# A change to a kernel

A Trainium2 kernel in raw Bass. Each change is traced through the code before it is run; then its result is given, and at the end why.

## The inputs

From the reference program:

~~~python
D_MODEL = 1024
BATCH = 1
SEQ = 256
DEPTH = 1
N_MEM = 256
D_MIX = D_MODEL
DN_HEADS = 4
DN_HEAD_DIM = 128
DN_WIDTH = DN_HEADS * DN_HEAD_DIM
CONV_WIDTH = 4
CHUNK = 64
S5_WIDTH = D_MIX - DN_WIDTH
S5_CH_PER_GROUP = 16
S5_GROUPS = S5_WIDTH // S5_CH_PER_GROUP
S5_STATE = 64
X_HEADS = 4
X_HEAD_DIM = D_MODEL // X_HEADS
D_FF = -(-8 * D_MODEL // (3 * 256)) * 256
EPS = 1e-6
OFF_Q = 0
OFF_K = OFF_Q + DN_WIDTH
OFF_V = OFF_K + DN_WIDTH
OFF_Z = OFF_V + DN_WIDTH
OFF_A = OFF_Z + DN_WIDTH
OFF_B = OFF_A + DN_HEADS
OFF_U = OFF_B + DN_HEADS
D_IN = OFF_U + S5_WIDTH
DEPTH_2 = 2
HEAD_DIM = 64
N_HEADS = D_MODEL // HEAD_DIM
N_SB_HEADS = N_HEADS // 2
N_MOBA_HEADS = N_HEADS - N_SB_HEADS
N_FOX_HEADS = N_HEADS
Q_BLOCK = 128
MOBA_BLOCK = 256
MOBA_TOPK = 3
ROPE_THETA = 10000.0
MEM_LEN = 256
XA_HEADS = 4
XA_HEAD_DIM = 64
XA_DIM = XA_HEADS * XA_HEAD_DIM
D_FF_2 = 2816
CONV_WIDTH_2 = 3
RMS_EPS = 1e-6
NEG_INF = -1e9
N_EVEN = (DEPTH_2 + 1) // 2
N_ODD = DEPTH_2 // 2
def setup_inputs(seed=0):
    out = dict(first_inputs(seed))
    for name, value in second_inputs(seed + 1).items():
        if name != "x":
            out[name + "_2"] = value
    return out
def setup_inputs(seed=0):
    import zlib
    import numpy as np
    out = dict(_drawn_inputs(seed))
    spreads = {}
    factors = {'norm_mix_g': 3.097,
     'dn_norm_g': 4.849,
     's5_a_re': 8.0,
     's5_a_im': 3.014,
     's5_b_re': 4.348,
     's5_b_im': 4.272,
     's5_c_re': 4.276,
     's5_c_im': 4.274,
     's5_log_dt': 3.15,
     's5_b_glu': 8.0,
     'norm_x_g': 8.0,
     'norm_mem_g': 8.0,
     'norm_ffn_g': 3.123,
     'norm_mix_g_2': 3.486,
     'norm_xa_g_2': 8.0,
     'norm_mem_g_2': 8.0,
     'norm_ffn_g_2': 2.951,
     'ffn_conv_b_2': 2.914,
     'final_norm_g_2': 2.791}
    for name, (base, spread) in spreads.items():
        noise = np.random.default_rng([zlib.crc32(name.encode()), seed]).standard_normal(out[name].shape)
        drawn = base * np.exp(spread * noise) if base else spread * noise
        out[name] = __import__('jax').numpy.asarray(drawn.astype(out[name].dtype))
    for name, factor in factors.items():
        out[name] = (out[name] * factor).astype(out[name].dtype)
    return out
~~~

## The kernel

This version passes the check below. Parts that the changes do not touch are left out, as marked.

~~~python
import itertools
from contextlib import ExitStack
import numpy as np
import concourse.bass as bass
from concourse import mybir
P = 128
T = 256
D = 1024
KD = D // P
TT = T // P
F32, F32R, BF16, I32 = mybir.dt.float32, mybir.dt.float32r, mybir.dt.bfloat16, mybir.dt.int32
ACT = mybir.ActivationFunctionType
# ... lines 13 to 16 left out
RAW_SLOTS = 6
SPLIT_SLOTS = 3
NEG = -1e9
# ... lines 20 to 22 left out
LINEARS = [
    ("w_in", "fm", 8, 21), ("m_k1", "fm", 8, 2), ("m_v1", "tok", 8, 2), ("m_k0", "fm", 8, 2), ("m_v0", "tok", 8, 2),
    ("x_v", "tok", 8, 8), ("x_k", "fm", 8, 8), ("glu", "fm", 4, 4), ("w_out", "fm", 8, 8), ("x_q", "fm", 8, 8), ("x_o", "fm", 8, 8), ("ffn0", "ffn", 8, NF),
    ("ab_q", "fm", 8, 8), ("ab_k", "fm", 8, 8), ("ab_v", "tok", 8, 8), ("ab_o", "fm", 8, 8),
    ("m_q0", "fm", 8, 2), ("m_o0", "fm", 2, 8), ("ffn1", "ffn", 8, NF),
    ("fox_q", "fm", 8, 8), ("fox_k", "fm", 8, 8), ("fox_f", "fm", 8, 1), ("fox_v", "tok", 8, 8), ("fox_o", "fm", 8, 8),
    ("m_q1", "fm", 8, 2), ("m_o1", "fm", 2, 8), ("ffn2", "ffn", 8, NF),
# ... lines 30 to 32 left out
    ROW[_name] = _n
    _n += 3 * NF if _kind == "ffn" else _k * _m // 8
# ... lines 35 to 40 stand in the diff
            b = name[:-2]
            yield from ((f"{b}_v", j) for j in range(4))
# ... lines 43 to 77 stand in the diff
ROPE_Q_AT = {2 * p + 1: p for p in range(4, 8)}
ROPE_K_AT = {2 * p + 2: p for p in range(4, 8)}
# ... lines 80 to 107 left out
def constants():
# ... lines 109 to 135 left out
    late = np.concatenate([keep, np.where(keep > 0, 0.0, NEG), rot], axis=1).astype(np.float32)
    return c, late
class Signals:
# ... lines 139 to 146 left out
    def inc(self, label, *events, by=1):
        sem = self.sem(label)
        self.counts[label] += by
        for e in events:
            assert e not in self.events, e
            self.events[e] = (label, self.counts[label])
        return sem, by
    def at(self, event):
        if self.known is None:
            return self.sem("first_pass"), 1
        label, value = self.known[event]
        return self.sem(label), value
# ... lines 159 to 165 stand in the diff
    for name in ("ffn0", "ffn1", "ffn2"):
        if FIRST[name] <= s < FIRST[name] + 3 * NF:
            return (s - FIRST[name]) % 3 == 2
    return s % 3 == 0
def build(nc, io, known):
    with ExitStack() as ctx:
        sig = Signals(nc, ctx, known)
        inc, at, last = sig.inc, sig.at, sig.last
# ... lines 174 to 181 stand in the diff
        BH, BL = sb("b_hi", [P, KD, T], F32R), sb("b_lo", [P, KD, T], F32R)
        RAW = sb("w_raw", [P, RAW_SLOTS, 1024])
        H = sb("h", [P, KD, T])
        K1, V1 = sb("k1", [P, KD, T]), sb("v1", [P, TT, D])
        KM, VM = sb("k_mem2", [P, 2, 2, T]), sb("v_mem2", [P, 2, TT, T])
# ... lines 187 to 189 left out
        R, MR1, MR2 = (sb(n, [P, T])[:] for n in ("rstd", "mem_rstd1", "mem_rstd2"))
        RC = sb("rstd_cols", [P, 3, TT])
        SQ = sb("squares", [P, 2, T])
        SMALL = sb("small", [P, 512])
# ... lines 194 to 199 left out
        def area(at_col, *shape):
            n = int(np.prod(shape))
            assert at_col + n <= ARENA_COLS, (at_col, n)
            v = ARENA[:, at_col:at_col + n]
            if len(shape) == 2:
                v = v.rearrange("p (a b) -> p a b", a=shape[0])
            if len(shape) == 3:
                v = v.rearrange("p (a b c) -> p a b c", a=shape[0], b=shape[1])
            return v
# ... lines 209 to 216 left out
        def sel(h, lo, n, w=P):
# ... lines 218 to 224 left out
        A = (AH, AL)
        B = (BH, BL)
# ... lines 227 to 238 left out
        YS = area(10752, 4, T)
# ... lines 240 to 284 left out
        COS, SIN, RT, POSF = (area(12800 + T * i, T) for i in range(4))
        POSI = area(15232, T).bitcast(I32)
# ... lines 287 to 292 stand in the diff
        @block.sync
        def _(sp):
            sp.dma_start(PARS[:], io["pars"]).then_inc(*inc("pars_landed", "pars", by=16))
            sp.dma_start(H[:], io["x"]).then_inc(*inc("x_landed", "x", by=16))
            for s in range(SLOTS):
                if s == 2:
                    sp.dma_start(CONS[:], io["cons"]).then_inc(*inc("cons_landed", "cons", by=16))
                if s == 3:
                    sp.dma_start(BRE, io["b_re"]).then_inc(*inc("b_re_landed", "b_re", by=16))
                    sp.dma_start(BIM, io["b_im"]).then_inc(*inc("b_im_landed", "b_im", by=16))
                    sp.dma_start(CRE, io["c_re"]).then_inc(*inc("c_re_landed", "c_re", by=16))
                    sp.dma_start(CIM, io["c_im"]).then_inc(*inc("c_im_landed", "c_im", by=16))
# ... lines 305 to 310 stand in the diff
                    sp.dma_start(POSI, io["pos"].to_broadcast([P, T])).then_inc(*inc("pos_landed", "pos", by=16))
                if s >= RAW_SLOTS:
                    sp.wait_ge(*at(("slot" if whole(s - RAW_SLOTS) else "w_lo", s - RAW_SLOTS)))
                sp.dma_start(RAW[:, s % RAW_SLOTS, :], io_w[ROW_OF[s]]).then_inc(
                    *inc(f"w_landed{s % RAW_SLOTS}", ("w_raw", s), by=16))
            for c in range(4):
                m = slice(2 * c, 2 * c + 2)
                sp.wait_ge(*at(("out", c)))
                sp.dma_start(io["out"][:, m, :], H[:, m, :]).then_inc(*inc("out_stored", ("stored", c), by=16))
            sp.wait_ge(*at(("stored", 3)))
        @block.tensor
        def _(pe):
# ... lines 323 to 327 left out
            def slot_ready(s):
                if whole(s):
# ... lines 330 to 333 left out
            def three(out, w, x, start, stop, weights_move=False, check=False):
                for n, (wi, xi) in enumerate(((0, 0), (0, 1), (1, 0))):
                    l, r = (x[xi], w[wi]) if weights_move else (w[wi], x[xi])
                    ins = mm(out, l, r, start=start and n == 0, stop=stop and n == 2, skip_group_check=check)
# ... lines 338 to 344 stand in the diff
                return RAW[:, s % RAW_SLOTS, b * P:(b + n) * P]
            def fm(name, m, x, x_ready, whole_sum=None, sums=None, ahead_of=()):
                K = SHAPE[name][0]
                out = acc_take((name, m))[:, 0:T]
                for n, k in enumerate(range(K)):
                    b = m * K + k
                    s = SLOT[name, b // 8]
                    if n in ahead_of:
                        ahead_of[n]()
                    if (m * K + n) % 8 == 0:
                        slot_ready(s)
                    if m == 0:
                        if sums:
                            sums(k)
                        pe.wait_ge(*at(x_ready(k)))
                    if whole(s):
                        ins = mm(out, raw(s, b % 8), x[:, k, :], start=n == 0, stop=n == K - 1)
                    else:
                        ins = three(out, blocks(s, b % 8), pair(x, k), n == 0, n == K - 1)
                    ev = ([("slot", s)] if (m * K + n) % 8 == 7 else []) + ([(name, m)] if n == K - 1 else [])
                    if ev:
                        ins.then_inc(*inc("product_done", *ev))
                if m == 0 and whole_sum:
                    whole_mean_square(whole_sum)
            def tok_slot(name, j, x, x_ready, sums=None, middle=None):
                K, M = SHAPE[name]
                w = min(M, 4)
                s = SLOT[name, j]
                slot_ready(s)
                for b in range(8 * j // w, 8 * (j + 1) // w):
                    nh, k = b // K, b % K
                    if middle and b * w % 8 == 4:
                        middle()
                    if k == 0:
                        for tt in range(TT):
                            acc_take((name, nh, tt))
                    if nh == 0:
                        pe.wait_ge(*at(x_ready(k)))
                    for tt in range(TT):
                        out = acc((name, nh, tt))[:, 0:w * P]
                        cols = slice(tt * P, tt * P + P)
                        if whole(s):
                            ins = mm(out, x[:, k, cols], raw(s, b * w % 8, w), start=k == 0, stop=k == K - 1)
                        else:
                            ins = three(out, blocks(s, b * w % 8, w), pair(x, k, cols), k == 0, k == K - 1,
                                        weights_move=True)
                        ev = ([("slot", s)] if b * w % 8 + w == 8 and tt == TT - 1 else [])
                        ev += [(name, nh, tt)] if k == K - 1 else []
                        if ev:
                            ins.then_inc(*inc("product_done", *ev))
                    if nh == 0 and sums:
                        sums(k)
# ... lines 397 to 584 left out
            def delta_on(i):
                pe.wait_ge(*at(("o_sq", i)))
                b = take(("on", i))
                mm(b[:, 0:T], con("ones_h", P), O_SQ[i], start=True, stop=True).then_inc(
                    *inc("delta_pe", ("on", i)))
            def delta_vt():
# ... lines 591 to 597 left out
                for h in range(4):
# ... lines 599 to 605 stand in the diff
                    for i, tag in enumerate(("mem2", "mem1")):
# ... lines 607 to 609 left out
                    ins.then_inc(*inc("sums_done", ("sum", "mem2", KD - 1), ("sum", "mem1", KD - 1)))
                if s in OUT_AT:
                    s5_out(OUT_AT[s])
                middle = None
                if s in LEVEL_AT:
                    delta_y(LEVEL_AT[s])
                    middle = lambda: delta_p(LEVEL_AT[s])
                if s == Y0_AT:
                    middle = lambda: delta_y(0)
                if s == VN0_AT:
                    delta_vn(0)
                    middle = delta_s1
                if s == KS_AT:
                    delta_ks()
                if s == VN1_AT:
# ... lines 625 to 633 stand in the diff
                    tok_slot(name, j, x, lambda k: ("whole", ready, k), middle=middle)
# ... lines 635 to 647 left out
                if s == BETA_AT:
                    delta_betas()
                if s == KK_AT:
                    delta_kk()
                if s == 22:
                    rstd_cols("mem2", MR2, bank[6])
                    rstd_cols("mem1", MR1, bank[7])
                if s in IN_AT:
# ... lines 656 to 661 stand in the diff
            def residual(name, x, x_ready, ahead_of=()):
                for m in range(KD):
                    fm(name, m, x, x_ready, ahead_of=ahead_of if m == 0 else ())
                    if name in ("m_o0", "m_o1") and m >= 2:
                        mean_square("f1" if name == "m_o0" else "f2", m - 2)
            residual("w_out", B, lambda k: ("mix_lo", "mix", k))
            HALF = (slice(0, 64), slice(64, 128))
            def x_scores(h):
                for m in (2 * h, 2 * h + 1):
                    pe.wait_ge(*at(("x_q", "scaled", m)))
                    pe.wait_ge(*at(("x_k", "scaled", m)))
                b = bank[2 + h]
                for tt in range(TT):
                    for j in range(2):
                        ins = mm(b[:, tt * T:(tt + 1) * T], QF[:, 2 * h + j, tt * P:(tt + 1) * P], K1[:, 2 * h + j, :],
                                 start=tt == 0 and j == 0, stop=j == 1, skip_group_check=True)
                ins.then_inc(*inc("scores_done", ("s", "xa", h)))
            def x_turn(h):
                pe.wait_ge(*at(("p", "xa", h)))
                for tt in range(TT):
                    for kt in range(TT):
                        ins = tp(bank[2 + h][:, kt * T + tt * P:kt * T + tt * P + P],
                                 XPROB[:, h % 2, tt, kt * P:(kt + 1) * P], ident)
                ins.then_inc(*inc("turned_done", ("tp", "xa", h)))
            def x_values(h):
                pe.wait_ge(*at(("pt", "xa", h)))
                pe.wait_ge(*at(("x_v", "out", 1, 1)))
                if h >= 2:
                    pe.wait_ge(*at(("o_free", "xa", h - 2)))
                o = bank[6 + h % 2]
                for dt in range(2):
                    for kt in range(TT):
                        c = h * 256 + dt * P
                        ins = mm(o[:, dt * T:(dt + 1) * T], V1[:, kt, c:c + P], XPROBT[:, h % 2, kt, :],
                                 start=kt == 0, stop=kt == TT - 1)
                ins.then_inc(*inc("values_done", ("o", "xa", h)))
            for u in range(KD):
                fm("x_q", u, A, lambda k: ("a_lo", "xa", k), whole_sum="xa")
                if u in X_SCORES_AT:
                    x_scores(X_SCORES_AT[u])
                if u in X_TURN_AT:
# ... lines 703 to 713 stand in the diff
                    if f < NF:
                        for g in range(2):
                            out = acc_take((name, 2 * f + g))[:, 0:T]
                            slot_ready(s)
                            for k in range(KD):
                                if f == 0 and g == 0:
                                    pe.wait_ge(*at(("a_lo", tag, k)))
                                ins = three(out, blocks(s, k), pair(A, k), k == 0, k == KD - 1)
                            ins.then_inc(*inc("product_done", ("slot", s), (name, f, g)))
# ... lines 723 to 729 left out
                    if f:
# ... lines 731 to 737 left out
                        ins.then_inc(*inc("product_done", ("slot", s), (name, "down", f - 1),
# ... lines 739 to 750 left out
            def pair_values(block_, p, ready, probs):
                pe.wait_ge(*at(ready))
# ... lines 753 to 761 left out
                else:
                    pe.wait_ge(*at(("pt", "fox" if block_ == "fox" else "moba", 6 if p < 7 else 7)))
# ... lines 764 to 778 left out
            def sb_scores(p):
                pe.wait_ge(*at(("ab_q", "scaled", p)))
                pe.wait_ge(*at(("ab_k", "scaled", p)))
# ... lines 782 to 802 left out
            def rope(name, p):
                pe.wait_ge(*at((name, "scaled", p)))
                if name == "ab_q" and p == 4:
                    pe.wait_ge(*at("late"))
# ... lines 807 to 850 left out
            def memory_attention(l):
                tag = f"xa{l}"
                for p in range(2):
                    pe.wait_ge(*at((f"m_q{l}", "scaled", p)))
                    pe.wait_ge(*at((f"m_k{l}", "scaled", p)))
                    for tt in range(TT):
                        for e, b in enumerate(pair_banks(p)):
                            ins = mm(bank[b][:, tt * T:(tt + 1) * T], QF[HALF[e], p, tt * P:(tt + 1) * P],
                                     KM[HALF[e], l, p, :], start=tt == 0, stop=True, skip_group_check=True)
# ... lines 860 to 865 stand in the diff
                            ins = tp(bank[2 + h][:, kt * T + tt * P:kt * T + tt * P + P],
# ... lines 867 to 872 left out
            def memory_values(l, h):
                tag, e = f"xa{l}", h % 2
# ... lines 875 to 885 left out
            def fox_scores(p):
                pe.wait_ge(*at(("fox_q", "scaled", p)))
                pe.wait_ge(*at(("fox_k", "scaled", p)))
# ... lines 889 to 891 left out
                if p >= 2:
                    pe.wait_ge(*at(("pt", "fox", p - 2)))
# ... lines 894 to 903 left out
                ins.then_inc(*inc("scores_done", ("s", "fox", p)))
# ... lines 905 to 922 left out
            residual("fox_o", B, lambda k: ("att_in", "fox", k), ahead_of={4: lambda: last_values("fox", "fox")})
            for m in range(2):
                fm("m_q1", m, A, lambda k: ("a_lo", "xa1", k), whole_sum="xa1")
            memory_attention(1)
            residual("m_o1", B, lambda k: ("att_in", "xa1", k))
            ffn("ffn2", "f2")
            for m in range(KD):
                mean_square("fin2", m)
# ... lines 931 to 944 stand in the diff
                act.preload_act_table_set("natural_log_exp_and_others")
            def silu_set():
                act.preload_act_table_set("silu_and_others")
            def square(tag, m, src, ready, scale=1.0):
                act.wait_ge(*at(ready))
# ... lines 950 to 954 left out
            def hi(tag, m, x, src, ready, after=None, key="a_hi"):
                act.wait_ge(*at(ready))
                if after:
                    act.wait_ge(*at(after))
                do(x[0][:, m, :], src, ACT.Copy).then_inc(*inc("input_hi", (key, tag, m)))
            def hi_gained(tag, m, x, src, g, ready):
                act.wait_ge(*at(ready))
                do(x[0][:, m, :], src, ACT.Copy, scale=par(g, m)).then_inc(*inc("input_hi", ("a_hi", tag, m)))
# ... lines 963 to 991 left out
            do(NCRE, CRE, ACT.Copy, scale=-1.0).then_inc(*inc("s5_act", "s5_ncre"))
            act.wait_ge(*at("c_im"))
            do(CIM, CIM, ACT.Copy, scale=-1.0).then_inc(*inc("s5_act", "s5_cneg"))
# ... lines 995 to 1000 left out
            def s5_lag0():
                act.wait_ge(*at("s5_lag0_ps"))
                do(LAG0, bank[5][:, 0:P].rearrange("p (a b) -> p a b", a=4), ACT.Copy).then_inc(*inc("s5_act", "s5_lag0"))
            def s5_ncare():
                act.wait_ge(*at("s5_care"))
                do(NCARE, CARE, ACT.Copy, scale=-1.0).then_inc(*inc("s5_act", "s5_ncare"))
# ... lines 1007 to 1015 left out
            def conv_first(c):
                act.wait_ge(*at(("xs", c)))
                do(QKV[:, c, :], XS[:, c % 2, :], ACT.Copy, scale=par("conv_w", 36 + c)).then_inc(
# ... lines 1019 to 1022 left out
            def tok_out(name, nh, dst, i, tts=range(TT)):
                w = min(SHAPE[name][1], 4) * P
                for tt in tts:
                    act.wait_ge(*at((name, nh, tt)))
                    do(dst[:, tt, nh * w:(nh + 1) * w], acc((name, nh, tt))[:, 0:w], ACT.Copy,
                       scale=RC[:, i, tt:tt + 1]).then_inc(
                        *inc("tok_out", (name, "out", nh, tt), ("acc", (name, nh, tt))))
# ... lines 1030 to 1071 left out
            def delta_s1():
                act.wait_ge(*at("s1"))
                do(S1, turn["s1"][0].rearrange("p (a b) -> p a b", a=4), ACT.Copy).then_inc(
                    *inc("delta_act", "s1s", ("free", "s1")))
            def delta_ot(c):
# ... lines 1077 to 1079 left out
                do(OT[:, :, c * P:(c + 1) * P], turn[("o", c)][0].rearrange("p (a b) -> p a b", a=4),
                   ACT.Copy).then_inc(*inc("delta_act", ("ot", c), ("free", ("o", c))))
# ... lines 1082 to 1084 left out
            def delta_on(i):
                act.wait_ge(*at(("on", i)))
                do(O_RSTD[i], turn[("on", i)][0][:, 0:T], ACT.Ln, bias=eps_c).then_inc(
                    *inc("delta_act", ("free", ("on", i))))
                act.wait_ge(*last("delta_act"))
                do(O_RSTD[i], O_RSTD[i], ACT.Exp, scale=-0.5).then_inc(*inc("delta_act", ("orn", i)))
            def delta_rhs():
                for half in range(2):
# ... lines 1093 to 1095 left out
                    for i in range(4):
                        h, c = 2 * half + i // 2, i % 2
                        ins = do(RHS[:, 2 * h + c, :], b[:, i * P:(i + 1) * P], ACT.Copy,
# ... lines 1099 to 1101 left out
                for h in range(4):
                    ins = do(KDEC[:, h, :], turn["kt"][0][:, h * P:(h + 1) * P], ACT.Copy,
# ... lines 1104 to 1110 stand in the diff
                if s in LEVEL_AT:
                    delta_ys(LEVEL_AT[s])
                if s == KS_AT:
                    delta_ot(0)
                if s == O1_AT:
                    delta_ot(1)
# ... lines 1117 to 1129 stand in the diff
                    conv_first(s - 5)
                if 7 <= s < 19:
# ... lines 1132 to 1139 left out
                    s5_ncare()
                if s in MEM_SUMS_AT:
# ... lines 1142 to 1149 stand in the diff
                    ln_exp()
                    rstd("mem2", MR2, bank[5][:, 0:T])
                    rstd("mem1", MR1, bank[5][:, T:2 * T])
# ... lines 1153 to 1173 stand in the diff
                    delta_l2_squares(L2_AT[s])
                if name == "x_v" and j % 4 == 3:
                    act.wait_ge(*at(("rc", "mem1")))
                    tok_out(name, j // 4, V1, 1)
                if s == GATES_AT + 1:
# ... lines 1179 to 1196 stand in the diff
                glu_out(m)
            for m in range(4):
                hi("mix", 4 + m, B, YS[:, m, :], ("y_g", m), key="mix_hi")
            def residual(name, tag, g):
                K, M = SHAPE[name]
                for m in range(KD):
                    ahead(FIRST[name] + (m * K + K - 1) // 8)
                    hi_gained(tag, m, A, H[:, m, :], g, ("h", tag, m))
                    square(tag, m, H[:, m, :], ("h", tag, m))
                ahead(FIRST[name] + K * M // 8)
                ln_exp()
                rstd(tag, R)
# ... lines 1209 to 1217 left out
            def values_hi(tag, p, src, n=1):
                act.wait_ge(*at(("o", tag, p)))
                do(BH[:, p * n:(p + 1) * n, :], src, ACT.Copy).then_inc(*inc("values_hi", ("o_hi", tag, p)))
            def pair_hi(tag, p):
                values_hi(tag, p, values_bank(p)[:, 0:T].unsqueeze(1))
            def x_exps(h):
                if h >= 2:
                    act.wait_ge(*at(("tp", "xa", h - 2)))
                exps("xa", 0, h, 448 + 16 * (h % 2), [XPROB[:, h % 2, tt, :] for tt in range(TT)],
                     [bank[2 + h][:, tt * T:(tt + 1) * T] for tt in range(TT)]).then_inc(
                        *inc("exp_done", ("exp", "xa", h)))
            def x_turned(h):
                act.wait_ge(*at(("tp", "xa", h)))
                if h >= 2:
                    act.wait_ge(*at(("o", "xa", h - 2)))
                do(XPROBT[:, h % 2, :, :], bank[2 + h].rearrange("p (a b) -> p a b", a=2), ACT.Copy).then_inc(
# ... lines 1234 to 1243 left out
            def pair_turned(tag, p):
# ... lines 1245 to 1248 left out
                do(turned[p], PS[:, b:b + 2, 0:384], ACT.Copy).then_inc(*inc("probs_turned", ("pt", tag, p)))
# ... lines 1250 to 1254 left out
            def memory_turned(tag, h):
                act.wait_ge(*at(("tp", tag, h)))
                do(MPROBT[h // 2][:, h % 2, :, :], bank[2 + h].rearrange("p (a b) -> p a b", a=2), ACT.Copy).then_inc(
                    *inc("probs_turned", ("pt", tag, h)))
            def memory_attention(tag):
                memory_exps(tag, 0)
                memory_exps(tag, 1)
                memory_exps(tag, 2)
                memory_turned(tag, 0)
# ... lines 1264 to 1283 stand in the diff
            residual("x_o", "f0", "g_ffn")
            def rope_angles():
# ... lines 1286 to 1290 left out
            def ffn(name, tag, tag_next, g_next, conv=None):
                silu_set()
                s = FIRST[name]
                for f in range(NF + 1):
# ... lines 1295 to 1311 left out
                    if f < NF:
# ... lines 1313 to 1317 left out
                        do(BH[:, f % 3, :], FA[:, f % 2, :], ACT.Copy).then_inc(*inc("ffn_act_hi", ("act_hi", tag, f)))
# ... lines 1319 to 1332 left out
            do(MR2, MR2, ACT.Ln, bias=eps_c).then_inc(*inc("rstd", "mx0_ln"))
            act.wait_ge(*at("mx0_ln"))
            do(MR2, MR2, ACT.Exp, scale=-0.5).then_inc(*inc("rstd", "mx0_second"))
# ... lines 1336 to 1388 left out
                    pair_exps("fox", FOX_SCORES_AT[u - 1])
                if u - 1 in FOX_VALUES_AT:
                    pair_hi("fox", FOX_VALUES_AT[u - 1])
            tok_out("fox_v", 1, VF, 0, (0,))
            for p in range(4, 8):
                pair_hi("fox", p)
            residual("fox_o", "xa1", "g2_xa1")
            plain("m_q1")
            memory_attention("xa1")
            residual("m_o1", "f2", "g2_ffn1")
            ffn("ffn2", "f2", "fin2", None, conv=1)
# ... lines 1400 to 1413 stand in the diff
                ins.then_inc(*inc(label, *events))
                dve.wait_ge(*last(label))
            def lo_gained(tag, m, x, src, g):
                dve.wait_ge(*at(("a_hi", tag, m)))
                v.scalar_tensor_tensor(x[1][:, m, :], src, par(g, m), x[0][:, m, :].bitcast(F32),
                                       ALU.mult, ALU.subtract).then_inc(*inc("input_lo", ("a_lo", tag, m)))
            def lo(tag, m, x, src, key=("a_hi", "a_lo")):
                dve.wait_ge(*at((key[0], tag, m)))
                v.tensor_tensor(x[1][:, m, :], src, x[0][:, m, :].bitcast(F32), ALU.subtract).then_inc(
                    *inc("input_lo", (key[1], tag, m)))
# ... lines 1424 to 1434 left out
            for m in range(KD):
                v.tensor_scalar(XG[:, m, :], H[:, m, :], par("g_mix", m), None, ALU.mult).then_inc(
# ... lines 1437 to 1458 left out
            def s5_outputs():
# ... lines 1460 to 1466 left out
                v.tensor_tensor(NCAIM, NCAIM, CAX, ALU.subtract).then_inc(*inc("s5_vec", "s5_ncaim"))
# ... lines 1468 to 1524 left out
            def w_in_out(m):
                dve.wait_ge(*at(("w_in", m)))
# ... lines 1527 to 1549 left out
            def scaled(name, m, dst, r, scale=1.0):
                t = (name, m)
                dve.wait_ge(*at((name, m)))
                v.scalar_tensor_tensor(dst, acc(t)[:, 0:T], scale, r, ALU.mult, ALU.mult).then_inc(
                    *inc("scaled_out", (name, "scaled", m), ("acc", t)))
# ... lines 1555 to 1575 left out
            def delta_cols():
# ... lines 1577 to 1581 left out
                for half in range(2):
# ... lines 1583 to 1589 left out
                    v.tensor_tensor(SMALL[:, 436 + 2 * half:438 + 2 * half], g_last, COL[:, 2 * half:2 * half + 2],
                                    ALU.subtract).then_inc(*inc("delta_vec", ("dt_arg", half)))
# ... lines 1592 to 1626 left out
            def delta_first():
                dve.wait_ge(*at(("bk", 0)))
                v.tensor_tensor(XTC, id32, DTC[0], ALU.subtract).then_inc(*inc("delta_vec", ("xt", 0)))
                dve.wait_ge(*at(("y", 0)))
                v.tensor_tensor(XC, id32, eight(("y", 0)), ALU.subtract).then_inc(
# ... lines 1632 to 1677 left out
            def delta_o_norm(i):
                dve.wait_ge(*at(("orn", i)))
                step(v.scalar_tensor_tensor(OT[:, i, :], OT[:, i, :], par("dn_g"), O_RSTD[i], ALU.mult,
                                            ALU.mult), ("o_n", i), label="delta_vec")
                v.tensor_tensor(OT[:, i, :], OT[:, i, :], Z[:, i, :], ALU.mult).then_inc(
                    *inc("delta_vec", ("o_n2", i)))
            for s, (name, j) in enumerate(STEPS):
# ... lines 1685 to 1697 left out
                for m in MEM1_AT.get(s, ()):
                    dve.wait_ge(*at(("a_hi", "mem1", m)))
                    v.scalar_tensor_tensor(BL[:, m, :], MEM1[:, m, :], par("g_mem", m), BH[:, m, :].bitcast(F32),
                                           ALU.mult, ALU.subtract).then_inc(*inc("input_lo", ("whole", "mem1", m)))
# ... lines 1702 to 1711 left out
                if name == "w_in":
                    w_in_out(j)
                if s == 0:
# ... lines 1715 to 1727 stand in the diff
                    cols("mem2", 2, bank[6])
                    cols("mem1", 1, bank[7])
                if s in Y_AT:
                    s5_y(Y_AT[s])
                if s - 1 in L2_AT:
                    delta_norm(L2_AT[s - 1])
                if s == GATES_AT - 1:
                    delta_gate_rows()
                if s == GATES_AT:
                    delta_cols()
                if s == GATES_AT + 1:
                    delta_decays()
                if s == KK_AT:
                    delta_kk()
                    delta_bands()
                    for l in range(3):
# ... lines 1744 to 1752 stand in the diff
                v.tensor_tensor(YS[:, m, :], YS[:, m, :], SG[:, m, :], ALU.mult).then_inc(
                    *inc("delta_vec", ("y_g", m)))
            for m in range(4):
                lo("mix", m, B, OT[:, m, :], ("mix_hi", "mix_lo"))
            for m in range(4):
                glu_gate(m)
            for m in range(4):
                lo("mix", 4 + m, B, YS[:, m, :], ("mix_hi", "mix_lo"))
# ... lines 1761 to 1767 left out
            def residual(name, tag, g):
                K, M = SHAPE[name]
                for m in range(KD):
                    ahead(FIRST[name] + (m * K + K - 1) // 8)
                    t = (name, m)
                    dve.wait_ge(*at((name, m)))
                    step(v.tensor_tensor(H[:, m, :], H[:, m, :], acc(t)[:, 0:T], ALU.add),
                         ("h", tag, m), ("acc", t), label="h_made")
                    if m:
                        lo_gained(tag, m - 1, A, H[:, m - 1, :], g)
                        square_sum(tag, m - 1)
                lo_gained(tag, KD - 1, A, H[:, KD - 1, :], g)
                square_sum(tag, KD - 1)
            def values_lo(tag, p, src, n=1):
                dve.wait_ge(*at(("o_hi", tag, p)))
                s = slice(p * n, (p + 1) * n)
                v.tensor_tensor(BL[:, s, :], src, BH[:, s, :].bitcast(F32), ALU.subtract).then_inc(
# ... lines 1785 to 1799 left out
            def x_max(h):
                if h >= 2:
                    dve.wait_ge(*at(("exp", "xa", h - 2)))
# ... lines 1803 to 1847 left out
            dve.wait_ge(*at(("r", "xa")))
            for u in range(1, KD + 1):
                scaled("x_q", u - 1, QF[:, u - 1, :], R[:], 1.0 / 16)
# ... lines 1851 to 1854 left out
                if u < KD:
                    ahead(FIRST["x_q"] + u)
                if u - 1 in X_VALUES_AT:
# ... lines 1858 to 1865 stand in the diff
                ahead(s)
                dve.wait_ge(*at(("r", tag)))
                for f in range(NF + 1):
# ... lines 1869 to 1903 left out
                    if f < NF:
                        dve.wait_ge(*at(("act_hi", tag, f)))
                        v.tensor_tensor(BL[:, f % 3, :], FA[:, f % 2, :], BH[:, f % 3, :].bitcast(F32),
                                        ALU.subtract).then_inc(*inc("ffn_act_lo", ("act_lo", tag, f)))
# ... lines 1908 to 1964 left out
            for u in range(1, 20):
                if u <= 16:
                    q_or_k("ab", u - 1)
                if u == 1:
                    dve.wait_ge(*at("late"))
# ... lines 1970 to 2051 left out
        def _(pool):
# ... lines 2053 to 2058 left out
            turns, _, sin_, cos_, sinh_ = (SMALL[:, 80 + 16 * i:96 + 16 * i] for i in range(5))
# ... lines 2060 to 2095 left out
            step(g.tensor_tensor(ci, ci, nr, ALU.subtract))
# ... lines 2097 to 2101 left out
            g.affine_select(out=BFC[:, 1, :], in_=BFC[:, 1, :], compare_op=ALU.is_ge, fill=NEG, base=0,
                            pattern=[[-1, P]], channel_multiplier=1).then_inc(*inc("pool_step", "bf_mask"))
# ... lines 2104 to 2111 stand in the diff
                    pool.wait_ge(*at(("sq", tag, m)))
                    if m > 1:
                        pool.wait_ge(*at(("ssq", tag, m - 1)))
                    g.tensor_tensor(MEM_SQ[:, i, :], MEM_SQ[:, i, :], SQ[:, sq_slot(tag, m), :], ALU.add).then_inc(
                        *inc("mem_squares_summed", ("ssq", tag, m)))
# ... lines 2117 to 2123 stand in the diff
    steps = [("l2", i) for i in range(4)] + [("gb", 0), ("gb", 1), "g_cols", "b_cols", ("bb", 0), ("bb", 1)]
# ... lines 2125 to 2197 left out
def kernel(**inputs):
# ... lines 2199 to 2201 left out
    w_in = a["w_in"][0]
# ... lines 2203 to 2205 left out
    fox = a["fox_w_in_2"][0]
# ... lines 2207 to 2253 left out
    cons, late = constants()
# ... lines 2255 to 2262 left out
    def built(known):
        nc = bacc.Bacc("TRN2", target_bir_lowering=False, num_devices=1)
        io = {n: nc.dram_tensor(f"in_{n}", x.shape, mybir.dt.from_np(x.dtype), kind="ExternalInput").ap()
              for n, x in arrays.items()}
        io["out"] = nc.dram_tensor("out_h", (P, KD, T), F32, kind="ExternalOutput").ap()
        return nc, build(nc, io, known)
    _, events = built(None)
    nc, _ = built(events)
# ... lines 2271 to 2273 left out
~~~

## The check

Each version is built for the chip and then run in the instruction-level simulator with its race detector on. The run must end, and the outputs must be finite and agree with the reference within bounds. A version can fail by a data race, a semaphore race, a deadlock, NaN or inf, wrong values, a read of memory that it has not written, or a refusal by the build. The simulator fills memory that was never written with NaN and refuses most reads of bytes that still belong to an earlier tile.

## Change 1, to the kernel above

~~~diff
--- before.py
+++ after.py
@@ -35,6 +35,7 @@
 SLOTS = _n
 def unit(b, u):
     return (f"{b}_{'qk'[u % 2]}", u // 2) if u < 16 else (f"{b}_v", u - 12)
+LATE_MEMORY = {"x_q": "m_k1", "m_q0": "m_v1"}
 def in_turn():
     for name, kind, k, m in LINEARS:
         if name in ("ab_q", "fox_q"):
@@ -43,35 +44,36 @@
             if b == "fox":
                 yield "fox_f", 0
             yield from (unit(b, u) for u in range(20))
-        elif name[:3] in ("ab_", "fox") and name[-2:] != "_o":
+        elif name[:3] in ("ab_", "fox") and name[-2:] != "_o" or name in ("m_k1", "m_v1"):
             continue
         else:
             yield from ((name, j) for j in range(3 * NF if kind == "ffn" else k * m // 8))
+            if name in LATE_MEMORY:
+                yield from ((LATE_MEMORY[name], j) for j in range(2))
 SLOT = {x: s for s, x in enumerate(in_turn())}
 ROW_OF = [ROW[name] + j for name, j in SLOT]
 FIRST = {name: SLOT[name, 0] for name in ROW}
+SLOT_NAME = [name for name, _ in SLOT]
 SHAPE = {name: (k, m) for name, _, k, m in LINEARS}
 KIND = {name: kind for name, kind, _, _ in LINEARS}
-STEPS = [(name, j) for name in ("w_in", "m_k1", "m_v1", "m_k0", "m_v0", "x_v", "x_k")
+STEPS = [(name, j) for name in ("w_in", "m_k0", "m_v0", "x_v", "x_k")
          for j in range(SHAPE[name][0] * SHAPE[name][1] // 8)]
-ROUND_AT = (4, 8, 12, 16, 19, 21, 23, 25)
+ROUND_AT = (4, 7, 10, 13, 16, 18, 20, 22)
 ARG_AT = {s: n for n, s in enumerate(ROUND_AT)}
 IN_AT = {s + 1: n for n, s in enumerate(ROUND_AT)}
 SCAN_AT = {s + 2: n for n, s in enumerate(ROUND_AT)}
 TABLES_AT = {s + 1: n for n, s in enumerate(ROUND_AT)}
 BACK_AT = {s + 3: n for n, s in enumerate(ROUND_AT)}
-OUT_AT = {13: 0, 21: 1, 26: 2, 30: 3}
-Y_AT = {14: 0, 22: 1, 27: 2, 31: 3}
-L2_AT = {25 + i: i for i in range(4)}
-GATES_AT, BETA_AT, KK_AT, Y0_AT = 29, 30, 31, 33
-LEVEL_AT = {34 + i: i + 1 for i in range(6)}
-VT_AT = 32
-VN0_AT, KS_AT, VN1_AT, O1_AT = 40, 41, 42, 43
-ON_AT = 44
-MEM2B_AT = {6 + m: m for m in range(KD)}
-MEM2A_AT = {14 + m: m for m in range(KD)}
-MEM1_AT = {25 + i: range(2 * i, 2 * i + 2) for i in range(4)}
-MEM_SUMS_AT = {11 + m: m for m in range(KD)}
+OUT_AT = {12: 0, 18: 1, 23: 2, 27: 3}
+Y_AT = {13: 0, 19: 1, 24: 2, 28: 3}
+L2_AT = {22 + i: i for i in range(4)}
+GATES_AT, BETA_AT, KK_AT, Y0_AT = 26, 27, 28, 30
+LEVEL_AT = {31 + i: i + 1 for i in range(6)}
+VT_AT = 29
+VN0_AT, KS_AT, VN1_AT, O1_AT = 37, 38, 39, 40
+MEM2A_AT = {12 + m: m for m in range(KD)}
+MEM1_AT = {22 + i: range(2 * i, 2 * i + 2) for i in range(4)}
+MEM_SUMS_AT = {9 + m: m for m in range(KD)}
 SB_SCORES_AT = {2 * p + 2: p for p in range(4)}
 SB_CUM_AT = {2 * p + 4: p for p in range(4)}
 SB_VALUES_AT = {2 * p + 5: p for p in range(4)}
@@ -159,7 +161,13 @@
     def last(self, label):
         return self.sem(label), self.counts[label]
 def whole(s):
-    return s < FIRST["x_v"]
+    return SLOT_NAME[s] in ("w_in", "m_k0", "m_v0", "m_k1", "m_v1")
+def split_before(s):
+    return SPLIT_BEFORE[s]
+SPLIT = [s for s in range(SLOTS) if not whole(s)]
+SPLIT_BEFORE = list(itertools.accumulate((int(not whole(s)) for s in range(SLOTS)), initial=0))
+def ring(s):
+    return split_before(s) % SPLIT_SLOTS
 def lo_on_pool(s):
     if s < FIRST["w_out"] + 2:
         return False
@@ -174,8 +182,8 @@
         def sb(name, shape, dt=F32):
             return ctx.enter_context(nc.sbuf_tensor(name, shape, dt))
         with nc.sbuf_tensor("early", [P, 6144 + 4 * KD * T], F32) as EARLY:
-            XG, MEM2, MEM2B = (EARLY[:, 6144 + KD * T * i:6144 + KD * T * (i + 1)].rearrange(
-                "p (a b) -> p a b", a=KD) for i in range(3))
+            XG, MEM2 = (EARLY[:, 6144 + KD * T * i:6144 + KD * T * (i + 1)].rearrange(
+                "p (a b) -> p a b", a=KD) for i in range(2))
         WHI = sb("w_hi", [P, SPLIT_SLOTS, 1024], F32R)
         WLO = sb("w_lo", [P, SPLIT_SLOTS, 1024], F32R)
         AH, AL = sb("a_hi", [P, KD, T], F32R), sb("a_lo", [P, KD, T], F32R)
@@ -287,6 +295,7 @@
         CQ, CK = area(13824, T), area(14080, T)
         CB = area(15232, T).bitcast(BF16).rearrange("p (a b) -> p a b", a=2)
         LATE = area(14336, LATE_COLS)
+        MEM2L = area(16384, KD, T)
         sb_keep, sb_neg, rot_m = LATE[:, 0:384], LATE[:, 384:768], LATE[:, 768:768 + P]
         io_w = io["weights"]
         block = ctx.enter_context(nc.Block())
@@ -305,6 +314,9 @@
                 if s == 5:
                     sp.dma_start(MEM1, io["mem1"]).then_inc(*inc("mem1_landed", "mem1", by=16))
                     sp.dma_start(MEM2, io["mem2"]).then_inc(*inc("mem2_landed", "mem2", by=16))
+                if s == FIRST["w_out"] + 6:
+                    sp.wait_ge(*at(("o", 1)))
+                    sp.dma_start(MEM2L, io["mem2"]).then_inc(*inc("mem2_again", "mem2l", by=16))
                 if s == FIRST["ffn0"] + 8:
                     sp.wait_ge(*at(("h", "f0", 0)))
                     sp.dma_start(LATE, io["late"]).then_inc(*inc("late_landed", "late", by=16))
@@ -338,7 +350,7 @@
                 return ins
             def blocks(s, b, n=1):
                 c = slice(b * P, (b + n) * P)
-                return WHI[:, s % SPLIT_SLOTS, c], WLO[:, s % SPLIT_SLOTS, c]
+                return WHI[:, ring(s), c], WLO[:, ring(s), c]
             def pair(x, k, cols=slice(0, T)):
                 return x[0][:, k, cols], x[1][:, k, cols]
             def raw(s, b, n=1):
@@ -599,7 +611,7 @@
                     ins = tp(b[:, h * P:(h + 1) * P], QKV[:, 4 + h, 0:P], ident)
                 ins.then_inc(*inc("delta_pe", "kt"))
             for s, (name, j) in enumerate(STEPS):
-                x, ready = {"w_in": (XG, "x"), "m_k1": (MEM2B, "mem2b"), "m_v1": (MEM2B, "mem2b"),
+                x, ready = {"w_in": (XG, "x"),
                             "m_k0": (MEM2, "mem2a"), "m_v0": (MEM2, "mem2a"), "x_v": (B, "mem1"),
                             "x_k": (B, "mem1")}[name]
                 if s == 20:
@@ -625,9 +637,6 @@
                     delta_vn(1)
                 if s == O1_AT:
                     delta_o1()
-                if s == ON_AT:
-                    for i in range(4):
-                        delta_on(i)
                 if KIND[name] == "fm":
                     fm(name, j, x, lambda k: ("whole", ready, k), ahead_of={4: middle} if middle else ())
                 else:
@@ -656,6 +665,8 @@
                     s5_in(IN_AT[s])
                 if s == VT_AT:
                     delta_vt()
+            for i in range(4):
+                delta_on(i)
             glu = lambda m: fm("glu", m, A, lambda k: ("glu_lo", "glu", k))
             for m in range(4):
                 glu(m)
@@ -703,11 +714,11 @@
                     x_turn(X_TURN_AT[u])
                 if u in X_VALUES_AT:
                     x_values(X_VALUES_AT[u])
-            x_scores(3)
-            x_turn(2)
+            late = lambda k: ("whole", "mem2l", k)
+            fm("m_k1", 0, MEM2L, late, ahead_of={2: lambda: x_scores(3), 6: lambda: x_turn(2)})
             x_values(2)
-            x_turn(3)
-            residual("x_o", B, lambda k: ("att_in", "xa", k), ahead_of={6: lambda: x_values(3)})
+            fm("m_k1", 1, MEM2L, late, ahead_of={2: lambda: x_turn(3), 6: lambda: x_values(3)})
+            residual("x_o", B, lambda k: ("att_in", "xa", k))
             def ffn(name, tag):
                 s = FIRST[name]
                 for f in range(NF + 1):
@@ -860,6 +871,8 @@
                             if tt == 1:
                                 ins.then_inc(*inc("scores_done", ("s", tag, 2 * p + e)))
                 for h in range(4):
+                    if l == 0 and h % 2 == 0:
+                        tok_slot("m_v1", h // 2, MEM2L, late)
                     pe.wait_ge(*at(("p", tag, h)))
                     for tt in range(TT):
                         for kt in range(TT):
@@ -931,14 +944,14 @@
         @block.scalar
         def _(act):
             do = nc.scalar.activation
-            done = [FIRST["x_v"]]
+            done = [0]
             def ahead(s):
-                while done[0] <= min(s + SPLIT_SLOTS - 1, SLOTS - 1):
-                    n = done[0]
+                while done[0] < min(split_before(s) + SPLIT_SLOTS, len(SPLIT)):
+                    n = SPLIT[done[0]]
                     act.wait_ge(*at(("w_raw", n)))
-                    if not whole(n - SPLIT_SLOTS):
-                        act.wait_ge(*at(("slot", n - SPLIT_SLOTS)))
-                    do(WHI[:, n % SPLIT_SLOTS, :], RAW[:, n % RAW_SLOTS, :], ACT.Copy).then_inc(
+                    if done[0] >= SPLIT_SLOTS:
+                        act.wait_ge(*at(("slot", SPLIT[done[0] - SPLIT_SLOTS])))
+                    do(WHI[:, ring(n), :], RAW[:, n % RAW_SLOTS, :], ACT.Copy).then_inc(
                         *inc("w_hi_made", ("w_hi", n)))
                     done[0] += 1
             def ln_exp():
@@ -1104,7 +1117,7 @@
                              scale=SMALL[:, 436 + h:437 + h])
                 ins.then_inc(*inc("delta_act", "kdec", ("free", "kt")))
             def gained(tag, m, dst, src, g):
-                act.wait_ge(*at(tag[0:4]))
+                act.wait_ge(*at(tag if tag == "mem2l" else tag[0:4]))
                 do(dst[:, m, :], src[:, m, :], ACT.Copy, scale=par(g, m)).then_inc(
                     *inc("mem_gained", ("whole", tag, m)))
             for s, (name, j) in enumerate(STEPS):
@@ -1117,13 +1130,7 @@
                     for i in range(4):
                         delta_o_sq(i)
                     ln_exp()
-                if s == ON_AT:
-                    for i in range(2):
-                        delta_on(i)
                 ahead(s)
-                if s == ON_AT:
-                    for i in range(2, 4):
-                        delta_on(i)
                 if s == VN0_AT:
                     delta_s1()
                 if 5 <= s < 17:
@@ -1142,8 +1149,6 @@
                     m = MEM_SUMS_AT[s]
                     square("mem2", m, MEM2[:, m, :], "mem2")
                     square("mem1", m, MEM1[:, m, :], "mem1")
-                if s in MEM2B_AT:
-                    gained("mem2b", MEM2B_AT[s], MEM2B, MEM2, "g2_mem1")
                 if s in MEM2A_AT:
                     gained("mem2a", MEM2A_AT[s], MEM2, MEM2, "g2_mem0")
                 if s == 20:
@@ -1153,21 +1158,20 @@
                     silu_set()
                 for m in MEM1_AT.get(s, ()):
                     act.wait_ge(*at("mem1"))
-                    act.wait_ge(*at(("slot", FIRST["m_v1"] + 1)))
                     do(BH[:, m, :], MEM1[:, m, :], ACT.Copy, scale=par("g_mem", m)).then_inc(
                         *inc("input_hi", ("a_hi", "mem1", m)))
                 if s == 21:
                     act.wait_ge(*at(("z", 3)))
                     do(Z, Z, ACT.Silu).then_inc(*inc("conv_act", "silu_z"))
-                if s == 26:
+                if s == 23:
                     act.wait_ge(*at("ab"))
                     do(GATE[32:36, 1, :], GATE[32:36, 1, :], ACT.Sigmoid).then_inc(*inc("delta_act", "beta_rows"))
                     ln_exp()
-                if s == 27:
+                if s == 24:
                     delta_gate_rows()
-                if name in ("m_v0", "m_v1") and j == 1:
+                if name == "m_v0" and j == 1:
                     act.wait_ge(*at(("rc", "mem2")))
-                    tok_out(name, 0, VM[:, int(name[3]), :, :], 2)
+                    tok_out(name, 0, VM[:, 0, :, :], 2)
                 if s - 1 in L2_AT:
                     delta_l2_norm(L2_AT[s - 1])
                 if s in L2_AT:
@@ -1179,18 +1183,22 @@
                     delta_exps()
                 if s == VT_AT + 1:
                     delta_rhs()
-                if s == 37:
+                if s == 33:
                     act.wait_ge(*at(("s5_y", 3)))
                     do(YS, YS, ACT.Gelu_apprx_tanh).then_inc(*inc("delta_act", "gelu"))
-                if 40 <= s < 44:
-                    m = s - 40
+                if 36 <= s < 40:
+                    m = s - 36
                     hi("glu", m, A, YS[:, m, :], "gelu", after=("slot", FIRST["m_v0"] + 1), key="glu_hi")
             def glu_out(m):
                 ahead(FIRST["glu"] + m // 2)
                 act.wait_ge(*at(("glu", m)))
                 do(SG[:, m, :], acc(("glu", m))[:, 0:T], ACT.Sigmoid,
                    bias=par("b_glu", m)).then_inc(*inc("delta_act", ("sg", m), ("acc", ("glu", m))))
+            for i in range(2):
+                delta_on(i)
             ahead(FIRST["glu"])
+            for i in range(2, 4):
+                delta_on(i)
             for m in range(4):
                 hi("mix", m, B, OT[:, m, :], ("o_n2", m), after=("slot", FIRST["x_k"] + 7), key="mix_hi")
             for m in range(4):
@@ -1264,20 +1272,25 @@
                 memory_exps(tag, 3)
                 for h in range(1, 4):
                     memory_turned(tag, h)
+                if tag == "xa0":
+                    tok_out("m_v1", 0, VM[:, 1, :, :], 2)
                 for p in range(2):
                     values_hi(tag, p, bank[6 + p][:, 0:T].unsqueeze(1))
             residual("w_out", "xa", "g_x")
             for u in range(KD):
                 ahead(FIRST["x_q"] + u)
+                if u:
+                    gained("mem2l", u - 1, MEM2L, MEM2L, "g2_mem1")
                 if u - 1 in X_TURN_AT:
                     x_turned(X_TURN_AT[u - 1])
                 if u - 1 in X_SCORES_AT:
                     x_exps(X_SCORES_AT[u - 1])
                 if u - 1 in X_VALUES_AT:
                     x_hi(X_VALUES_AT[u - 1])
+            gained("mem2l", KD - 1, MEM2L, MEM2L, "g2_mem1")
             x_hi(1)
+            x_exps(3)
             x_turned(2)
-            x_exps(3)
             x_hi(2)
             x_turned(3)
             x_hi(3)
@@ -1400,14 +1413,14 @@
         @block.vector
         def _(dve):
             v = nc.vector
-            done = [FIRST["x_v"]]
+            done = [0]
             def ahead(s):
-                while done[0] <= min(s + SPLIT_SLOTS - 1, SLOTS - 1):
-                    n = done[0]
+                while done[0] < min(split_before(s) + SPLIT_SLOTS, len(SPLIT)):
+                    n = SPLIT[done[0]]
                     if not lo_on_pool(n):
                         dve.wait_ge(*at(("w_hi", n)))
-                        v.tensor_tensor(WLO[:, n % SPLIT_SLOTS, :], RAW[:, n % RAW_SLOTS, :],
-                                        WHI[:, n % SPLIT_SLOTS, :].bitcast(F32), ALU.subtract).then_inc(
+                        v.tensor_tensor(WLO[:, ring(n), :], RAW[:, n % RAW_SLOTS, :],
+                                        WHI[:, ring(n), :].bitcast(F32), ALU.subtract).then_inc(
                             *inc("w_lo_made", ("w_lo", n)))
                     done[0] += 1
             def step(ins, *events, label="vector_step"):
@@ -1715,13 +1728,9 @@
                     s5_inputs()
                 if s == 1:
                     s5_inputs_before()
-                if name in ("m_k0", "m_k1"):
-                    l = int(name[3])
+                if name == "m_k0":
                     dve.wait_ge(*at(("r", "mem2")))
-                    scaled(name, j, KM[:, l, j, :], MR2[:])
-                if s == ON_AT:
-                    for i in range(4):
-                        delta_o_norm(i)
+                    scaled(name, j, KM[:, 0, j, :], MR2[:])
                 if name == "x_k":
                     scaled("x_k", j, K1[:, j, :], MR1[:])
                 if s == 22:
@@ -1744,9 +1753,11 @@
                         couple(l)
                 if s == Y0_AT:
                     delta_first()
-                if 40 <= s < 44:
-                    lo("glu", s - 40, A, YS[:, s - 40, :], ("glu_hi", "glu_lo"))
+                if 36 <= s < 40:
+                    lo("glu", s - 36, A, YS[:, s - 36, :], ("glu_hi", "glu_lo"))
             ahead(FIRST["glu"])
+            for i in range(4):
+                delta_o_norm(i)
             ahead(FIRST["glu"] + 1)
             def glu_gate(m):
                 dve.wait_ge(*at(("sg", m)))
@@ -1858,8 +1869,10 @@
                     x_lo(X_VALUES_AT[u - 1])
             x_max(3)
             x_norm(3)
+            scaled("m_k1", 0, KM[:, 1, 0, :], MR2[:])
             x_lo(2)
             x_lo(3)
+            scaled("m_k1", 1, KM[:, 1, 1, :], MR2[:])
             residual("x_o", "f0", "g_ffn")
             def ffn(name, tag, tag_next, g_next, conv=None):
                 s = FIRST[name]
@@ -2104,8 +2117,8 @@
             def lo_part(n):
                 if lo_on_pool(n):
                     pool.wait_ge(*at(("w_hi", n)))
-                    g.tensor_tensor(WLO[:, n % SPLIT_SLOTS, :], RAW[:, n % RAW_SLOTS, :],
-                                    WHI[:, n % SPLIT_SLOTS, :].bitcast(F32), ALU.subtract).then_inc(
+                    g.tensor_tensor(WLO[:, ring(n), :], RAW[:, n % RAW_SLOTS, :],
+                                    WHI[:, ring(n), :].bitcast(F32), ALU.subtract).then_inc(
                         *inc("w_lo_pool", ("w_lo", n)))
             for m in range(1, KD):
                 for i, tag in enumerate(("mem2", "mem1")):
@@ -2117,7 +2130,7 @@
             pool.wait_ge(*at(("s5_y", 3)))
             g.memset(X64, 0.0)
             g.memset(XT, 0.0).then_inc(*inc("pool_zeros", "xt_zero"))
-            for n in range(FIRST["x_v"], SLOTS):
+            for n in SPLIT:
                 lo_part(n)
         return sig.events
 def delta_banks(bank):
~~~

### Trace

1. The diff in order.
- Tables: `m_k1` moves behind `x_q` and `m_v1` behind `m_q0`. `STEPS` loses both, and the step tables shift.
- `whole` has a new body, and `SPLIT`, `split_before` and `ring` are new. They choose the `WHI`/`WLO` slot.
- `MEM2B` goes. `MEM2L` is a new arena view, at columns 16384 to 18431.
- SP loads `mem2` again before slot `FIRST["w_out"] + 6`, after `("o", 1)`.
- PE: `blocks` uses `ring`, `delta_on` leaves the step loop, `m_k1` runs around the x attention and `m_v1` inside `memory_attention(0)`.
- ACT: new `ahead` bounds, `gained` for `mem2l`, shifted step numbers, moved `delta_on`, `tok_out` of `m_v1`, and `x_exps(3)` before `x_turned(2)`.
- DVE: new `ahead`, moved `delta_o_norm`, moved `scaled("m_k1", ...)`.
- Pool: `lo_part` over `SPLIT`.

2. Slot numbers. `w_in` has 8·21/8 = 21 slots, 0 to 20. `m_k0` has 21 and 22, `m_v0` 23 and 24, `x_v` 25 to 32, `x_k` 33 to 40. That gives 41 steps, so `LEVEL_AT` ends at 36, `O1_AT` is 40 and `x_k` ends at 40. `ROW_OF` still looks up each name's row, and every (name, j) is yielded once, so the weight rows follow their names.

3. Is the ring consistent? `SPLIT[0]` = 25, `SPLIT_BEFORE[25]` = 0, so `ring(25)` = 0, then 1, 2, 0. The writer, `blocks` and `lo_part` all use `ring`. Reuse waits on `("slot", SPLIT[done[0] - SPLIT_SLOTS])`, which is the earlier owner of the same ring place. Whole slots take no ring place, since `fm` and `tok_slot` read `raw(s, ...)` for them. This part is coherent.

4. Does SP's refill of `RAW` still match? For slot s it waits for `("slot", s - 6)` when that slot is whole, else for `("w_lo", s - 6)`. The late `m_k1` and `m_v1` slots emit `("slot", s)` from `fm` and `tok_slot`. The refill of slot 25 waits for `("slot", 19)`, slot 26 for `("slot", 20)`, and slot 27 for `("slot", 21)`, the first `m_k0` slot.

5. `ahead` on ACT, by hand. Before: `done = [FIRST["x_v"]]` = 29 and the test was `done[0] <= min(s + 2, ...)`, so at s = 0 it compared 29 <= 2 and did nothing. The first conversion came at s = 27. After: `done = [0]`, and the test is `done[0] < min(split_before(s) + SPLIT_SLOTS, len(SPLIT))`. At s = 0, `split_before(0)` = 0, so the bound is 3 and the loop runs three times at once, with n = 25, 26 and 27. `ahead(s)` stands at the loop's own indentation, after the `ln_exp()` block, with no condition. So in step 0 ACT issues `act.wait_ge(*at(("w_raw", 25)))`, then the waits for 26 and 27.

6. Can `w_raw` 27 arrive while ACT sits in step 0? SP must pass `("slot", 21)` first. That event is made by PE's `fm("m_k0", 0, MEM2, ...)`. With m == 0 it runs `pe.wait_ge(*at(x_ready(k)))`, with `x_ready(k)` = `("whole", "mem2a", k)`. The only printed writer of that event is ACT's `gained("mem2a", MEM2A_AT[s], MEM2, MEM2, "g2_mem0")`, under `if s in MEM2A_AT`, and `MEM2A_AT` = {12: 0, ..., 19: 7}. These come in ACT's program order after step 0. The semaphore value recorded for each event lies above anything reached without that increment: the `mem_gained` label is incremented by ACT's `gained` alone, whose first calls are those of steps 12 to 19.

7. The cycle is then: ACT in step 0 waits for `w_raw` 27; SP waits for `("slot", 21)`; PE waits for `("whole", "mem2a", 0)`; ACT would make it at step 12. The Trainium skill (TensorE and PSUM pages) gives ScalarE a strict FIFO queue, so the later `gained` cannot overtake the blocked wait. Two-pass building does not help, since `known` only supplies values and no order changes.

8. Does the stop come even earlier? ACT waits first for `w_raw` 25, hence `("slot", 19)`. `conv_first(s - 5)` on ACT reads `XS[:, c % 2, :]`, two places, at steps 5 to 16. The DVE side of `XS` is in lines left out, so whether PE stalls before slot 19 is open. DVE's own `ahead` has the same bound of 3, and it waits for `("w_hi", 25)` unless the part is on Pool. `lo_on_pool(25)` is False, because 25 < `FIRST["w_out"] + 2`. Its call in the step loop is in lines left out. Either stall would be the same kind, and the cycle of step 7 needs neither.

9. Could something break first? In step 0 ACT's first `WHI` write needs `w_raw` 25. `WHI` shares bytes with the first 6144 columns of `EARLY`, since `EARLY` is 6144 + 8192 columns and is released before `WHI` (6144 with `WLO`), `AH`, `AL`, `BH`, `BL`. No printed line uses those columns early, so an early write of `WHI` could race only with a left-out one. That stays a possibility only.

10. `MEM2L`: the arena's owners near column 16384 and `ARENA_COLS` are left out. `LATE` ends at 14336 + 896 = 15232 and `CB`/`POSI` at 15488, both below 16384. `at(("o", 1))` orders the load behind PE's second delta output, but which reads this covers is not printed. The eight `gained` calls precede `m_k1`, and `m_v1` reads the same data.

11. The remaining moves. `BH` for `mem1` loses its wait on `m_v1`, whose operand `MEM2B` lay in `BH`; with `MEM2B` gone nothing printed needs it. The glu `hi` writes into `AH` still wait for `m_v0`'s last slot. `x_exps(3)` before `x_turned(2)` follows PE's new order: `x_scores(3)` at n = 2, `x_turn(2)` at n = 6. `delta_on` moves together on PE, ACT and DVE.

12. Weighing. The cycle in step 7 rests on printed lines, holds on every schedule and is met in step 0 of ACT's loop. An arena or `EARLY` overlap is only possible. The forecast is that the run stops with the engines waiting on one another.

Verdict before the run: it deadlocks (chance of passing: 3 in 100).

### Result

The version deadlocked.

~~~text
DeadlockException: Deadlock detected!
simulate(): machine quiescent with 23 timeline(s) still parked — deadlock:
  core 0 I-11031: parked on SemWait { wait: SyncWait { sync_type: semaphore, id: 103, ant_name: Some("w_landed1"), wait_mode: sem_ge_imm, wait_value: Some(80), wait_reg: None }, receive_overhead_ns: 8 }
  core 0 I-13596: parked on SemWait { wait: SyncWait { sync_type: semaphore, id: 138, ant_name: Some("w_hi_made"), wait_mode: sem_ge_imm, wait_value: Some(1), wait_reg: None }, receive_overhead_ns: 7 }
[cut]
~~~

## Trying a fix

Steps 5 to 8 found it. The message parks ACT at `w_landed1` >= 80, the fifth load of that RAW place, slot 25 (`w_raw` 25), and DVE at `w_hi_made` >= 1, its conversion. A repair must hold the first three ring places back until their own step.

~~~diff
--- before.py
+++ after.py
@@ -947,5 +947,6 @@
             done = [0]
             def ahead(s):
-                while done[0] < min(split_before(s) + SPLIT_SLOTS, len(SPLIT)):
+                while done[0] < min(split_before(s) + SPLIT_SLOTS, len(SPLIT)) and (
+                        done[0] >= SPLIT_SLOTS or SPLIT[done[0]] <= s):
                     n = SPLIT[done[0]]
                     act.wait_ge(*at(("w_raw", n)))
@@ -1416,5 +1417,6 @@
             done = [0]
             def ahead(s):
-                while done[0] < min(split_before(s) + SPLIT_SLOTS, len(SPLIT)):
+                while done[0] < min(split_before(s) + SPLIT_SLOTS, len(SPLIT)) and (
+                        done[0] >= SPLIT_SLOTS or SPLIT[done[0]] <= s):
                     n = SPLIT[done[0]]
                     if not lo_on_pool(n):
~~~

Slots 25, 26 and 27 are now converted in their own steps, when SP needs only slots 19, 20 and 21 finished. The late bounds stay as they were. Waiting that long also keeps `WHI` writes off the front of `EARLY` while early steps run. The new risk is a left-out wait in step 24 or 25 that needs PE one step further on; the untested `MEM2L` columns are a second one that the deadlock hid. The start should be cured, the rest is likely. Chance of passing: 66 in 100.

The patched version passed the check.

The run confirms that the stop is gone and that `MEM2L` passes; no chip ran it. The patch cures the fault. It gives up the two steps by which the first conversion used to run ahead of `x_v`. "A repair must hold the first three ring places back until their own step" is too strong: the load of slot 25 needs only slot 19 released. That DVE holds the `w_hi_made` wait is likely, not printed. Neither hunk was tested alone.

## Why change 1 failed

The rule comes from the code: an engine must not wait in its stream for a load that depends on its own later work. Before the change `done` started at `FIRST["x_v"]` = 29 and the bound was a slot number, `s + SPLIT_SLOTS - 1`, so the first conversion fell at s = 27. After it `done` is an index into `SPLIT` and the bound counts split slots. At s = 0 the bound is already 3, so ACT asks for slot 25 before the steps that let SP load it. The Trainium skill gives ScalarE and VectorE strict FIFO queues, so a chip would hang too (not run).

The trace in hindsight. The forecast was right, and step 5 decided it. Step 7 does not hold in "ACT in step 0 waits for `w_raw` 27": the message shows the wait for slot 25, so slots 26 and 27 were not yet asked for. Step 12 repeats this with "is met in step 0". The `mem2a` cycle follows from the printed lines, but it was not reached. Step 8 had the real place, slot 25 behind `("slot", 19)`, and left it open; why PE stalls before that slot rests on left-out lines. Steps 9 and 10 rested partly on such lines too. Step 11 is wrong to call `x_scores(3)` before `x_turn(2)` PE's new order: the removed lines already had it, and only ACT's order changed. Step 9's early `WHI` write is gone in the patched version, which first converts at step 25.

To carry over. When the bound of a prefetch loop on an in-order engine is rewritten, compute it at the first step, and check that no load it waits for depends on slots whose release needs that engine's later steps.
